# A change to a kernel

A Trainium2 kernel in raw Bass. Each change is traced through the code before it is run; then its result is given, and at the end why.

## The inputs

From the reference program:

~~~python
D_MODEL = 1024
BATCH = 1
SEQ = 512
DEPTH = 1
CTX_LEN = 256
GRID_W = 64
NORM_EPS = 1e-6
A_GROUPS = 8
A_WIDTH = 1024
A_GW = A_WIDTH // A_GROUPS
A_CHUNK = 128
B_HEADS = 8
B_HEAD_DIM = 128
B_WIDTH = B_HEADS * B_HEAD_DIM
B_CHUNK = 64
SHORT_CONV = 3
D_FF = 2816
FFN_CONV = 3
OFF_K = 0
OFF_V = OFF_K + B_WIDTH
OFF_BA = OFF_V + B_WIDTH
OFF_Q = OFF_BA + 4 * B_HEADS
OFF_Z = OFF_Q + B_WIDTH
OFF_U = OFF_Z + B_WIDTH
OFF_AV = OFF_U + A_WIDTH
OFF_GA = OFF_AV + A_WIDTH
OFF_GB = OFF_GA + D_MODEL
IN_COLS = OFF_GB + D_MODEL
STATE_COLS = OFF_Q
_first_inputs = first_inputs
_narrow_inputs = first_inputs
DEPTH_2 = 2
HEAD_DIM = 64
NA_HEADS = 8
NA_WIDTH = NA_HEADS * HEAD_DIM
WIN_R = 8
WIN_C = 16
GQA_Q_HEADS = 8
GQA_KV_HEADS = 2
GQA_GROUP = GQA_Q_HEADS // GQA_KV_HEADS
GQA_WIDTH = GQA_Q_HEADS * HEAD_DIM
GQA_KV_WIDTH = GQA_KV_HEADS * HEAD_DIM
Q_BLOCK = 128
ROPE_THETA = 10000.0
ROT_AXIS = HEAD_DIM // 2
EPS = 1e-6
KV_COLS = 2 * NA_WIDTH + 2 * GQA_KV_WIDTH
def setup_inputs(seed=0):
    out = dict(first_inputs(seed))
    for name, value in second_inputs(seed + 1).items():
        if name != "x":
            out[name + "_2"] = value
    return out
def setup_inputs(seed=0):
    import zlib
    import numpy as np
    out = dict(_drawn_inputs(seed))
    spreads = {}
    factors = {'ctx_2': 8.0,
     'b_ada_2': 8.0,
     'norm_g_2': 8.0,
     'q_norm_a_2': 8.0,
     'k_norm_a_2': 8.0,
     'q_norm_b_2': 8.0,
     'k_norm_b_2': 8.0,
     'rpb_2': 8.0}
    for name, (base, spread) in spreads.items():
        noise = np.random.default_rng([zlib.crc32(name.encode()), seed]).standard_normal(out[name].shape)
        drawn = base * np.exp(spread * noise) if base else spread * noise
        out[name] = jnp.asarray(drawn.astype(out[name].dtype))
    for name, factor in factors.items():
        out[name] = (out[name] * factor).astype(out[name].dtype)
    return out
~~~

## The kernel

This version passes the check below. Parts that the changes do not touch are left out, as marked.

~~~python
from contextlib import ExitStack
import concourse.bass as bass
import numpy as np
from concourse import mybir
F32 = mybir.dt.float32
ACT = mybir.ActivationFunctionType
ALU = mybir.AluOpType
AX_X = mybir.AxisListType.X
P = 128
D = 1024
KT = D // P
SEQ, CTX = 512, 256
TOK = SEQ + CTX
XC, CC = SEQ // P, CTX // P
CH = XC + CC
HEADS = 8
LEVELS = 7
FF = 2816
FT = FF // P
# ... lines 20 to 22 left out
PAIRS = 4
# ... lines 24 to 28 left out
FREE = 1
T_PRE = 0
T_HEAD = T_PRE + 16
# ... lines 32 to 38 left out
L_QK, L_V, L_Z, L_MERGE, L_OUT, L_ALL = 0, 12, 18, 26, 50, 58
# ... lines 40 to 60 left out
def build(nc, a_stream, a_vecs, a_ident, a_con1, a_con2, a_x, a_ctx, a_ctx2, a_wba, a_lnrows, a_ws, a_bs, a_bias,
          a_out, stop=99, a_dbg=None):
    ctx = ExitStack()
    with ctx:
        arena = ctx.enter_context(nc.sbuf_tensor("arena", [P, 53000], F32))
        psum = ctx.enter_context(nc.psum_tensor("psum", [P, 8, 512], F32))
        sems = {}
        def s(name):
            if name not in sems:
                sems[name] = ctx.enter_context(nc.semaphore(name))
            return sems[name]
# ... lines 72 to 94 left out
        H = keep.take(KT, TOK)
        condv = keep.take(2, KT, 2)
        modT = keep.take(48, 2)
# ... lines 98 to 130 left out
        S = hp.take(2, 6, P)
        Vn = hp.take(2, XC, P)
        Vn2, Y = hp.take(2, P), hp.take(2, P)
        z2 = hp.take(SEQ)
# ... lines 135 to 147 left out
        G = fp.take(FT, SEQ)
# ... lines 149 to 152 left out
        kq_at = sp2.at
        KA = sp2.take(PAIRS, TOK)
        ATT = sp2.take(2 * PAIRS, TOK)
        KB = sp2.take(TOK)
        VAt = sp2.take(CH, NAW)
        VBt = sp2.take(CH, P)
        Qs, Ks, Vs = sp2.take(2, TOK), sp2.take(2, TOK), sp2.take(2, CH, P)
        table = sp2.take(2, 14 * GRID_W)
        Pr = arena[:, sqb_at:sqb_at + 3 * TOK].rearrange("p (a b) -> p a b", a=3)
        diag = sp2.take(3, P)
        st = sp2.take(3, 3)
        MG2_AT = sp2.at
        PT = sp2.take(2, CH, SEQ)
        PTc = arena[:, sp2.at:sp2.at + 2 * CC * CTX].rearrange("p (a b c) -> p a b c", a=2, b=CC)
        sp2.take(2 * CC * CTX)
        MG2 = arena[:, MG2_AT:MG2_AT + KT * TOK].rearrange("p (a b) -> p a b", a=KT)
        n2 = Region(MG2_AT, 53000)
        hsq, hrn, rt1, rt2 = n2.take(2, TOK), n2.take(2, TOK), n2.take(SEQ), n2.take(SEQ)
        m2 = Region(MG2_AT + KT * TOK, 53000)
# ... lines 172 to 177 stand in the diff
            return vecs[:, bass.ds(VEC[name] + j, 1)]
        level = con1[:, CON1["level"]:CON1["level"] + LEVELS * 2 * P].rearrange("p (l d c) -> p l d c", l=LEVELS, d=2)
        causal = con1[:, CON1["causal"]:CON1["causal"] + 2 * P].rearrange("p (d c) -> p d c", d=2)
        tri = con1[:, CON1["tri"]:CON1["tri"] + 2 * P].rearrange("p (d c) -> p d c", d=2)
# ... lines 182 to 185 left out
        def tile_of(d, c):
            return 4 * d + c if c < XC else 2 * XC + 2 * d + (c - XC)
# ... lines 188 to 191 left out
        rotT = con2[:, CON2["rot"]:CON2["rot"] + P]
# ... lines 193 to 204 left out
        def before(l, kind):
            done = [(x, k) for x in range(2) for k in range(2)][:2 * l + kind]
# ... lines 207 to 213 left out
        def _(sp):
# ... lines 215 to 217 left out
            with sp.Fori(1, last // RING) as i:
                for t in range(RING):
                    sp.wait_ge(s("used"), RING * i + t - (RING - 1))
                    sp.dma_start(ring[:, t, :], a_stream[RING * i + t]).then_inc(s(f"ring{t}"), 16)
            if stop > 10:
                sp.wait_ge(s("1xo"), KT + FREE)
                sp.dma_start(a_out, X[:, :, 0:SEQ]).then_inc(s("stored"), 16)
                sp.wait_ge(s("stored"), 16)
            if stop <= 10:
                sp.wait_ge(s("end"), 4)
                vs = [flat(X), flat(H)] + ([gA.rearrange("p a b c -> p (a b c)")] if stop == 5 else [])
                at = 0
# ... lines 230 to 233 left out
        def weights(pe, t, i=None, per=0):
            if i is None:
                pe.wait_ge(s(f"ring{t % RING}"), 16 * (t // RING + 1))
            else:
                pe.wait_ge(s(f"ring{t % RING}"), 16 * (t // RING + 1) + (16 * per // RING) * i)
            return ring[:, t % RING, :]
        @block.tensor
        def _(pe):
# ... lines 242 to 245 left out
            def mm(out, lhsT, rhs, start=True, stop=True):
                return pe.matmul(out, lhsT, rhs, start=start, stop=stop, skip_group_check=True)
            def product(t, rhs, bank, ctx_bank=None, i=None, per=0, kt=KT, k0=0, first=True, last=True):
# ... lines 249 to 254 left out
                m.then_inc(s("used"), 1)
            def mods(t, n, bank, which, i=None, per=0, j0=0):
                for j in range(n):
                    w = weights(pe, t + j, i, per)
                    for k in range(KT):
                        m = mm(psum[:, bank, 2 * (j0 + j):2 * (j0 + j) + 2], w[:, k * P:(k + 1) * P], condv[:, which, k, :],
                               k == 0, k == KT - 1)
                    m.then_inc(s("used"), 1)
# ... lines 263 to 272 left out
            with pe.Fori(0, 4) as i:
                pe.wait_ge(s("pre_mod"), i + FREE)
                mods(T_PRE, 4, 0, 0, i, 4)
            norm_sums(0, (1, 2), True)
            pe.wait_ge(s("H"), KT)
            for c in range(CH):
                for k in range(KT):
                    m = mm(psum[:, 3, 32 * c:32 * c + 32], H[:, k, coff(c):coff(c) + P], wba[:, k, :],
# ... lines 281 to 287 left out
            for c in range(CH):
                m = pe.transpose(psum[0:16, 5 + c // 4, (c % 4) * P:(c % 4 + 1) * P], gt[:, 1, c, :], ident)
            m.then_inc(s("gcT"), 1)
            if stop <= 5:
                pe.wait_ge(s("end"), 2)
                pe.nop().then_inc(s("end"), 1)
                return
# ... lines 295 to 301 stand in the diff
                m.then_inc(s("R"), 1)
                product(T_HEAD, H, 0, 1, i, 8)
                pe.wait_ge(s("eR"), i + 1)
                for d in range(2):
                    mm(psum[:, 2 + 3 * d, :].rearrange("p (a b) -> p a b", a=4), ident,
                       causal[:, d, None, :].to_broadcast([P, 4, P]), False, True)
                    m = mm(psum[:, 3, CTX * d:CTX * d + CTX].rearrange("p (a b) -> p a b", a=2), ident,
                           causal[:, d, None, :].to_broadcast([P, 2, P]), False, True)
                m.then_inc(s("Rm"), 1)
                pe.wait_ge(s("ob"), i + FREE)
                product(T_HEAD + 1, H, 4, None, i, 8)
                pe.wait_ge(s("squares"), 2 * i + 1)
                mm(psum[:, 0, :], ones, sqk[:, 0:SEQ])
                mm(psum[:, 1, 0:CTX], ones, sqk[:, SEQ:TOK]).then_inc(s("ssum"), 1)
                product(T_HEAD + 2, H, 6, 7, i, 8)
# ... lines 317 to 331 left out
                for l in range(LEVELS):
# ... lines 333 to 340 left out
                    if l == 0:
# ... lines 342 to 345 left out
                        m.then_inc(s("qk"), 1)
# ... lines 347 to 356 left out
                    if l == 1:
                        pe.wait_ge(s("silu"), 4 * i + 3)
                        pe.wait_ge(s("qke"), 2 * i + 2)
                        for c in range(CH):
                            m = pe.transpose(psum[:, 6 + c // 4, (c % 4) * P:(c % 4 + 1) * P],
                                             sv[:, coff(c):coff(c) + P], ident)
# ... lines 363 to 372 stand in the diff
                        for d in range(2):
# ... lines 374 to 400 stand in the diff
                    for d in range(2):
                        mm(o, S[:, d, walk(d).index(c), :], qg[:, d, c * P:(c + 1) * P], d == 0, False)
                        m = mm(o, Vn[:, d, c, :], QKE[:, d, c * P:(c + 1) * P], False, d == 1)
                m.then_inc(s("O"), 1)
# ... lines 405 to 411 stand in the diff
                    w = weights(pe, T_VA + 4 * hf + q)
                    for kk in range(2):
                        k = 2 * q + kk
                        for tb in range(XC):
                            m = mm(psum[:, 4 * hf + tb, :], H[:, k, tb * P:(tb + 1) * P],
                                   w[:, kk * SEQ:(kk + 1) * SEQ], k == 0, k == KT - 1)
                    m.then_inc(s("used"), 1)
            with pe.Fori(0, 4) as i:
                for j in range(2):
                    pe.wait_ge(s("va"), 4)
                    pe.wait_ge(s("u"), 2 * i + FREE)
                    product(T_U + j, H, j, None, i, 4)
                pe.wait_ge(s("ada_u"), i + FREE)
                mods(T_U + 2, 2, 2, 1, i, 4)
            pe.wait_ge(s("vn"), XC)
# ... lines 427 to 436 left out
            pe.wait_ge(s("ada_u"), 4 + FREE)
            with pe.Fori(0, 8) as i:
                pe.wait_ge(s("mb"), i + FREE)
                product(T_MERGE, OB, 0, None, i, 8)
                product(T_MERGE + 1, H, 1, None, i, 8)
                pe.wait_ge(s("ma"), i + FREE)
                product(T_MERGE + 2, U, 2, None, i, 8)
                product(T_MERGE + 3, H, 3, None, i, 8)
                pe.wait_ge(s("ada_m"), i + FREE)
                mods(T_MERGE + 4, 4, 4, 1, i, 8)
            pe.wait_ge(s("mg"), 8 + FREE)
            with pe.Fori(0, 4) as i:
                for j in range(2):
                    pe.wait_ge(s("xo"), 2 * i + FREE)
                    product(T_OUT + j, MG, 5 + j, None, i, 4)
                pe.wait_ge(s("ada_o"), i + FREE)
                mods(T_OUT + 2, 2, 7, 1, i, 4)
            norm_sums(1, (0, 1), False)
            pe.wait_ge(s("H"), 2 * KT)
            pe.wait_ge(s("ada_o"), 4 + FREE)
# ... lines 457 to 473 left out
            def attention(l, kind):
                t_at, x_at, g_at, o_at, p_at = before(l, kind)
                ts_, n, ends = two_pairs(l), len(tiles(l)), group_ends(l)
                def scores(i, u):
# ... lines 478 to 487 left out
                    if not q:
# ... lines 489 to 492 left out
                        mm(psum[:, bank + 1, 0:CTX], qt, K[:, SEQ:TOK]).then_inc(s("at_sc"), 1)
                    else:
                        mm(psum[:, bank, 0:CTX], qt, K[:, SEQ:TOK]).then_inc(s("at_sc"), 1)
                def transposes(i, u):
# ... lines 497 to 499 left out
                    pe.wait_ge(s("at_ptc"), 2 * n * i + t_at + u + FREE)
                    if not q:
                        pe.wait_ge(s("at_ptx"), 4 * XC * i + xs + x_at + FREE)
# ... lines 503 to 508 left out
                def values(i, u):
                    jj, a, q, _ = ts_[u]
                    xs = sum(1 for x in ts_[:u + 1] if not x[2])
                    pe.wait_ge(s("at_ptc"), 2 * n * i + u + 1 + t_at + FREE)
                    if not q:
                        pe.wait_ge(s("at_ptx"), 4 * XC * i + xs + x_at + FREE)
# ... lines 515 to 518 left out
                    for c in chunks:
                        rhs = PTc[:, a, c - XC, :] if q else PT[:, a, c, :]
                        m = mm(psum[HD * a:HD * a + HD, 6 + q, 0:CTX if q else SEQ], V[:, c, HD * a:HD * a + HD], rhs,
                               c == chunks[0], c == CH - 1)
# ... lines 523 to 531 left out
            for l in range(2):
                wide = l == 0
                T0 = T_B2 + L_ALL * l
                L = f"{l}"
# ... lines 536 to 554 stand in the diff
                        pe.wait_ge(s(L + "hrn"), 8 + j - 1 + FREE)
# ... lines 556 to 578 stand in the diff
                    for kk in range(2):
                        k = 2 * q + kk
                        for c in range(CH):
                            m = mm(psum[:, c, :], H[:, k, c * P:(c + 1) * P], w[:, kk * NAW:(kk + 1) * NAW],
                                   k == 0, k == KT - 1)
                    m.then_inc(s("used"), 1)
                pe.wait_ge(s(L + "va"), CH)
                for kind in range(2):
                    attention(l, kind)
                pe.wait_ge(s("at_att"), before(l, 1)[3] + PAIRS * (2 - l) + FREE)
                with pe.Fori(0, 2) as i:
                    for j in range(4):
                        pe.wait_ge(s(L + "z"), 4 * i + FREE)
                        product(T0 + L_Z + j, H, *(slot2(j) if wide else (slot2(j)[0], None)), i, 4)
                pe.wait_ge(s(L + "z"), 8 + FREE)
                with pe.Fori(0, 2) as i:
                    for j in range(4):
# ... lines 596 to 606 left out
                        m.then_inc(s("used"), 1)
                pe.wait_ge(s(L + "mg"), KT + FREE)
                with pe.Fori(0, 2) as i:
                    for j in range(4):
                        pe.wait_ge(s(L + "xo"), 4 * (2 - l) * i + FREE)
                        product(T0 + L_OUT + j, MG2, *(slot2(j) if wide else (slot2(j)[0], None)), i, 4)
        @block.scalar
        def _(act):
# ... lines 615 to 747 left out
            for hf in range(2):
                act.wait_ge(s("used"), T_VA + 4 * hf + 4)
# ... lines 750 to 758 left out
            act.wait_ge(s("vvar"), XC)
            f(vst[:, 3, :], vst[:, 2, :], ACT.Ln, scale=1.0 / D, bias=vec("eps")).then_inc(s("vroot"), 1)
            act.wait_ge(s("vroot"), 1)
            f(vst[:, 4, :], vst[:, 3, :], ACT.Exp, scale=-0.5).then_inc(s("vroot"), 1)
            with act.Fori(0, 4) as i:
                for j in range(2):
                    act.wait_ge(s("used"), T_U + 4 * i + j + 1)
                    f(U[:, bass.ds(2 * i + j, 1), :], psum[:, j:j + 1, :], ACT.Gelu_apprx_tanh).then_inc(s("u"), 1)
            with act.Fori(0, 8) as i:
                act.wait_ge(s("used"), T_MERGE + 8 * i + 2)
                f(tB, psum[:, 1, :], ACT.Tanh, scale=0.5).then_inc(s("tb"), 1)
                act.wait_ge(s("used"), T_MERGE + 8 * i + 4)
                f(tA, psum[:, 3, :], ACT.Tanh, scale=0.5).then_inc(s("ta"), 1)
            act.wait_ge(s("xo"), 8 + FREE)
# ... lines 773 to 775 left out
            with act.Fori(0, FT // 2) as i:
                for j in range(2):
                    act.wait_ge(s("used"), T_UP + 4 * i + 2 * j + 1)
                    f(cf[:, j, :], psum[:, 2 * j, :], ACT.Identity, scale=vecd("fconv", FT + 2 * i + j),
                      bias=vecd("fbias", 2 * i + j)).then_inc(s("fc"), 1)
                    act.wait_ge(s("ft"), 4 * i + 2 * j + 2)
                    f(gl[:, j, :], cf[:, j, :], ACT.Gelu_apprx_tanh).then_inc(s("fg"), 1)
            act.wait_ge(s("xd"), 8 + FREE)
# ... lines 784 to 787 left out
                act.nop().then_inc(s("end"), 1)
                return
            act.wait_ge(s("xd"), 8 + FREE)
            act.dma_start(con2, a_con2).then_inc(s("b2load"), 16)
# ... lines 792 to 804 stand in the diff
                f(hrn[:, j % 2, SEQ:TOK], psum[:, 5, 0:CTX], ACT.Ln, scale=1.0 / HD, bias=vec("eps"))\
# ... lines 806 to 812 stand in the diff
                def to_att(i, jj):
                    act.wait_ge(s("at_pv"), 2 * (2 - l) * (2 * i + jj + 1) + g_at + FREE)
                    p = PAIRS * kind + 2 * i + jj
                    f(ATT[:, bass.ds(p, 1), 0:SEQ], psum[:, 6:7, :], ACT.Copy, scale=0.5).then_inc(s("at_att"), 1)
                    if l == 0:
                        f(ATT[:, bass.ds(p, 1), SEQ:TOK], psum[:, 7:8, 0:CTX], ACT.Copy, scale=0.5)\
                            .then_inc(s("at_att"), 1)
                with act.Fori(0, 2) as i:
                    at = 2 * n * i + t_at
                    for u in range(2 * n + 3):
                        if u >= 3 and not ts_[u - 3][2]:
                            jj, a, _, b = ts_[u - 3]
                            act.wait_ge(s("at_tr"), at + u - 2 + FREE)
                            act.wait_ge(s("at_pv"), free_after(l, i, u - 3) + g_at + FREE)
                            f(PT[:, a, 0:XC, b * P:(b + 1) * P],
                              psum[:, 4, :].rearrange("p (a b) -> p a b", a=XC), ACT.Copy).then_inc(s("at_ptx"), 1)
                        if u < 2 * n:
                            w = CTX if ts_[u][2] else TOK
                            sc2 = flat(psum[:, 2 * (u % 2):2 * (u % 2) + 2, :])[:, 0:w]
                            act.wait_ge(s("at_mx"), at + u + 1)
                            act.wait_ge(s("at_tr"), at + max(u - 2, 0) + FREE)
                            f(Pr[:, u % 3, 0:w], sc2, ACT.Exp, bias=st[:, 0, u % 3:u % 3 + 1],
# ... lines 835 to 838 left out
            for l in range(2):
                wide = l == 0
                w_ = TOK if wide else SEQ
                T0 = T_B2 + L_ALL * l
                L = f"{l}"
                if l:
                    act.wait_ge(s("0xo"), 2 * KT + FREE)
                norm_act(3 + l, True)
                norm_root(3 + l, (0, 1), True)
                norm_shift(KT * (2 + l), ((0, SEQ, 0), (SEQ, TOK, 1)), adaT[:, 24 * l:24 * l + 8, :])
# ... lines 849 to 857 stand in the diff
                    .then_inc(s(L + "vb"), 1)
                act.wait_ge(s("used"), T0 + L_V + 6)
                for c in range(CH):
# ... lines 861 to 863 left out
                with act.Fori(0, 2) as i:
                    for j in range(4):
                        act.wait_ge(s("used"), T0 + L_Z + 4 * i + j + 1)
                        m = f(ztanh[:, j, 0:SEQ], psum[:, slot2(j)[0], :], ACT.Tanh, scale=0.5)
                        if wide:
                            m = f(ztanh[:, j, SEQ:TOK], psum[:, slot2(j)[1], 0:CTX], ACT.Tanh, scale=0.5)
                        m.then_inc(s(L + "zt"), 1)
                with act.Fori(0, 2) as i:
                    for j in range(4):
                        for g in range(2):
                            act.wait_ge(s("used"), T0 + L_MERGE + 12 * i + 3 * j + g + 1)
                            act.wait_ge(s(L + "mm"), 8 * i + 2 * j + FREE)
                            m = f(tg[:, g, 0:SEQ], psum[:, 2 * g, :], ACT.Tanh, scale=0.5)
                            if wide:
                                m = f(tg[:, g, SEQ:TOK], psum[:, 2 * g + 1, 0:CTX], ACT.Tanh, scale=0.5)
                            m.then_inc(s(L + "tg"), 1)
# ... lines 880 to 887 stand in the diff
            def bc2(v, n):
                return v[:, :, None].to_broadcast([P, n, 2])
            def gain_times_scale(n, gain, scale):
                stt(gmod, scale, 1.0, bc2(gain, KT), ALU.add, ALU.mult).then_inc(s("gmod"), 1)
                dve.wait_ge(s("gmod"), n + 1)
            def norm_scale(n, parts):
                dve.wait_ge(s("rnorm"), n + 1)
                for k in range(KT):
                    for (a, b, j) in parts:
                        m = stt(H[:, k, a:b], X[:, k, a:b], gmod[:, k, j:j + 1], rnorm[:, a:b], ALU.mult, ALU.mult)
# ... lines 898 to 900 left out
            cnd = condv.rearrange("p a k c -> p (a k c)")
            stt(cnd, flat(gt[:, 2])[:, 0:32], 1.0, vec("cond", 0, 32), ALU.add, ALU.mult).then_inc(s("cond"), 1)
            dve.wait_ge(s("cond"), 1)
            ts(cnd, cnd, 0.5, None, ALU.mult).then_inc(s("cond"), 1)
            with dve.Fori(0, 4) as i:
                dve.wait_ge(s("used"), 4 * i + 4)
                tt(modT[:, bass.ds(4 * i, 4), :], psum[:, 0, 0:8].rearrange("p (a b) -> p a b", a=4),
                   vecs[:, bass.ds(VEC["b_mod"] + 4 * i, 4), None].to_broadcast([P, 4, 2]), ALU.add)\
                    .then_inc(s("pre_mod"), 1)
            dve.wait_ge(s("pre_mod"), 4 + FREE)
# ... lines 911 to 924 left out
            tt(gt[:, 10], gt[:, 10], gt[:, 6], ALU.mult).then_inc(s("gs"), 1)
            dve.wait_ge(s("gln"), 1)
            dve.wait_ge(s("gs"), 3)
            tt(gt[:, 10], gt[:, 10], gt[:, 8], ALU.mult).then_inc(s("gs"), 1)
            stt(gt[:, 9], gt[:, 7], 1.0, gt[:, 6], ALU.is_equal, ALU.mult).then_inc(s("gs"), 1)
            dve.wait_ge(s("gs"), 5)
            tt(gt[:, 10], gt[:, 10], gt[:, 9], ALU.add).then_inc(s("gs"), 1)
# ... lines 932 to 960 left out
            with dve.Fori(0, HEADS) as i:
# ... lines 962 to 973 left out
                def silu(j, dst, src):
                    dve.wait_ge(s("tanh"), 4 * i + j + 1)
                    stt(dst, dst, 1.0, src, ALU.add, ALU.mult).then_inc(s("silu"), 1)
# ... lines 977 to 995 left out
                tt(qT, sq, sqq, ALU.mult).then_inc(s("kq"), 1)
                dve.wait_ge(s("ktr"), i + 1)
                dve.tensor_copy(flat(ktok[:, 0:XC, :]), psum[:, 5, :])
                dve.tensor_copy(flat(ktok[:, XC:CH, :]), psum[:, 3, 0:CTX]).then_inc(s("ktok"), 1)
                silu(2, sv, cbv)
                identb = ident[:, None, :].to_broadcast([P, 4, P])
                for l in range(LEVELS):
                    for g in range(3):
                        Tg, Ug = Tm[:, 4 * g:4 * g + 4, :], Um[:, 4 * g:4 * g + 4, :]
                        w = psum[:, 2 * g, :]
                        if l == 0:
                            dve.wait_ge(s("W"), 21 * i + g + 1)
                            tt(Tg, identb, A[:, 4 * g:4 * g + 4, :], ALU.subtract)
                            tt(Ug, identb, w.rearrange("p (a b) -> p a b", a=4), ALU.subtract).then_inc(s("TU"), 1)
# ... lines 1010 to 1015 left out
                    if l == 0:
                        dve.wait_ge(s("qk"), i + 1)
# ... lines 1018 to 1020 left out
                        for d in range(2):
                            tt(qg[:, d, :], qT, eR[:, d, 0:SEQ], ALU.mult).then_inc(s("qg"), 1)
                        head_decays(i + 1)
                for n in range(CH):
                    if n:
                        for d in range(2):
                            c = walk(d)[n]
                            dve.wait_ge(s("X"), 10 * i + 2 * (n - 1) + d + 1)
                            stt(Y[:, d, :], psum[:, 3 * d, 0:P], sc[:, 2, c, d:d + 1], vtok[:, c, :],
                                ALU.mult, ALU.add).then_inc(s("Y"), 1)
                    if n < CH - 1:
                        for d in range(2):
                            c = walk(d)[n]
                            end = coff(c) + (P - 1 if d == 0 else 0)
                            dve.wait_ge(s("D"), 10 * i + 2 * n + d + 1)
                            if n:
                                dve.wait_ge(s("S"), 10 * i + 2 * (n - 1) + d + 1)
                                stt(S[:, d, n + 1, :], S[:, d, n, :], eR[:, d, end:end + 1], psum[:, 3 * d + 2, 0:P],
# ... lines 1039 to 1049 stand in the diff
                dve.wait_ge(s("silu"), 4 * i + 4)
                stt(OB[:, bass.ds(i, 1), :], oo[:, None, :], vec("onorm"), z2[:, None, :], ALU.mult, ALU.mult)\
                    .then_inc(s("ob"), 1)
            dve.wait_ge(s("va"), 8)
            vs2 = vsum.rearrange("p (a b) -> p a b", b=2)
            tt(vst[:, 0, :, None], vs2[:, :, 0:1], vs2[:, :, 1:2], ALU.add).then_inc(s("vm"), 1)
# ... lines 1056 to 1059 left out
            for tb in range(XC):
# ... lines 1061 to 1063 left out
                tt(VA[:, tb, :], VA[:, tb, :], lnrows[:, 0, :], ALU.mult).then_inc(s("vc"), 1)
                dve.wait_ge(s("vc"), 2 * tb + 2)
                tt(VA[:, tb, :], VA[:, tb, :], lnrows[:, 1, :], ALU.add).then_inc(s("vn"), 1)
            def ada(name, t0, per, n, bank, at, i):
                dve.wait_ge(s("used"), t0 + per * i + per)
# ... lines 1069 to 1074 left out
            for g in range(8):
                dve.wait_ge(s("sp"), g + 1)
                tt(U[:, g, :], U[:, g, :], psum[:, 4 + g % 2, :], ALU.mult).then_inc(s("us"), 1)
            with dve.Fori(0, 8) as i:
                dve.wait_ge(s("tb"), i + 1)
                dve.wait_ge(s("mg"), i + FREE)
                stt(mB, tB, 1.0, psum[:, 0, :], ALU.add, ALU.mult).then_inc(s("mb"), 1)
                dve.wait_ge(s("ta"), i + 1)
                stt(mA, tA, 1.0, psum[:, 2, :], ALU.add, ALU.mult).then_inc(s("ma"), 1)
                dve.wait_ge(s("ma"), i + 1 + FREE)
                tt(MG[:, bass.ds(i, 1), :], mA[:, None, :], mB[:, None, :], ALU.add).then_inc(s("mg"), 1)
                ada("ada_m", T_MERGE, 8, 4, 4, 8, i)
            ts(gate, modT[:, 16:24, :], 0.5, None, ALU.mult).then_inc(s("gate"), 1)
            dve.wait_ge(s("gate"), 1)
            gatef = gate.rearrange("p k c -> p (k c)")
            with dve.Fori(0, 4) as i:
                for j in range(2):
                    dve.wait_ge(s("used"), T_OUT + 4 * i + j + 1)
                    stt(X[:, bass.ds(2 * i + j, 1), 0:SEQ], psum[:, 5 + j:6 + j, :], gatef[:, bass.ds(4 * i + 2 * j, 1)],
                        X[:, bass.ds(2 * i + j, 1), 0:SEQ], ALU.mult, ALU.add).then_inc(s("xo"), 1)
# ... lines 1095 to 1097 left out
            with dve.Fori(0, FT // 2) as i:
                for j in range(2):
# ... lines 1100 to 1104 left out
                    stt(c[:, :, 1:n], a[:, :, 0:n - 1], w0, c[:, :, 1:n], ALU.mult, ALU.add).then_inc(s("ft"), 1)
                    dve.wait_ge(s("ft"), 4 * i + 2 * j + 1)
                    stt(c[:, :, 0:n - 1], a[:, :, 1:n], w2, c[:, :, 0:n - 1], ALU.mult, ALU.add).then_inc(s("ft"), 1)
                    dve.wait_ge(s("fg"), 2 * i + j + 1)
                    dve.wait_ge(s("used"), T_UP + 4 * i + 2 * j + 2)
                    tt(G[:, bass.ds(2 * i + j, 1), :], gl[:, j:j + 1, :], psum[:, 2 * j + 1:2 * j + 2, :], ALU.mult)\
                        .then_inc(s("G"), 1)
            dve.tensor_copy(gate, modT[:, 40:48, :]).then_inc(s("gate"), 1)
            dve.wait_ge(s("gate"), 2)
            with dve.Fori(0, 2) as i:
                for j in range(4):
                    dve.wait_ge(s("used"), T_DOWN + 12 * i + 3 * j + 3)
                    stt(X[:, bass.ds(4 * i + j, 1), 0:SEQ], psum[:, 4 + j:5 + j, :], gatef[:, bass.ds(8 * i + 2 * j, 1)],
                        X[:, bass.ds(4 * i + j, 1), 0:SEQ], ALU.mult, ALU.add).then_inc(s("xd"), 1)
            dve.wait_ge(s("rnorm"), 3)
            for k in range(KT):
                stt(X[:, k, 0:SEQ], X[:, k, 0:SEQ], vec("final", k), rnorm[:, 0:SEQ], ALU.mult, ALU.mult)\
                    .then_inc(s("xf"), 1)
            if stop <= 10:
# ... lines 1124 to 1135 stand in the diff
                with dve.Fori(0, 2) as i:
                    at = 2 * n * i + t_at
                    for u in range(2 * n + 3):
                        if u >= 3:
                            _, a, q, b = ts_[u - 3]
                            dst = (PTc[:, a, :, b * P:(b + 1) * P] if q else PT[:, a, XC:CH, b * P:(b + 1) * P])
                            dve.wait_ge(s("at_tr"), at + u - 2 + FREE)
                            dve.wait_ge(s("at_pv"), free_after(l, i, u - 3) + g_at + FREE)
                            dve.tensor_copy(dst, psum[:, 5, 0:CTX].rearrange("p (a b) -> p a b", a=CC))\
                                .then_inc(s("at_ptc"), 1)
                        if 1 <= u <= 2 * n:
                            o = (u - 1) % 3
                            dve.wait_ge(s("at_P"), at + u + FREE)
                            dve.reciprocal(st[:, 2, o:o + 1], st[:, 1, o:o + 1]).then_inc(s("at_ri"), 1)
                            dve.wait_ge(s("at_ri"), at + u)
                            ts(diag[:, o, :], ident, st[:, 2, o:o + 1], None, ALU.mult).then_inc(s("at_diag"), 1)
                        if u < 2 * n:
                            w, o = (CTX if ts_[u][2] else TOK), u % 3
                            sc2 = flat(psum[:, 2 * (u % 2):2 * (u % 2) + 2, :])[:, 0:w]
                            dve.wait_ge(s("at_sc"), at + u + 1)
                            dve.tensor_reduce(st[:, 0, o:o + 1], sc2, AX_X, ALU.max, negate=True)\
                                .then_inc(s("at_mx"), 1)
            for l in range(2):
                wide = l == 0
                T0 = T_B2 + L_ALL * l
# ... lines 1161 to 1163 left out
                else:
                    dve.wait_ge(s("0xo"), 2 * KT + FREE)
                gain_times_scale(2 + l, vec("norm_2", 8 * l, 8), adaT[:, 24 * l + 8:24 * l + 16, :])
                norm_scale(3 + l, ((0, SEQ, 0), (SEQ, TOK, 1)))
                dve.wait_ge(s("b2load"), 32)
                for j in range(2):
# ... lines 1170 to 1183 stand in the diff
                        dve.wait_ge(s(L + "rot"), r + 1)
                        if r:
                            dve.wait_ge(s(L + "rd"), 2 * r)
                        tt(rt1, psum[:, 6, :], sinT, ALU.mult).then_inc(s(L + "rs"), 1)
                        tt(v, v, cosT, ALU.mult).then_inc(s(L + "rd"), 1)
                        dve.wait_ge(s(L + "rd"), 2 * r + 1)
                        dve.wait_ge(s(L + "rs"), r + 1)
                        tt(v, v, rt1, ALU.add).then_inc(s(L + "rd"), 1)
                for kind in range(2):
                    attention(l, kind)
                with dve.Fori(0, 2) as i:
                    for j in range(4):
                        dve.wait_ge(s(L + "zt"), 4 * i + j + 1)
                        zt = ztanh[:, j]
                        m = stt(zt[:, 0:SEQ], zt[:, 0:SEQ], 1.0, psum[:, slot2(j)[0], :], ALU.add, ALU.mult)
# ... lines 1199 to 1204 left out
                        tt(av, av, zt[:, None, 0:w_], ALU.mult).then_inc(s(L + "z"), 1)
                with dve.Fori(0, 2) as i:
                    for j in range(4):
                        n = bass.ds(4 * i + j, 1)
                        dve.wait_ge(s(L + "tg"), 8 * i + 2 * j + 2 + FREE)
                        dve.wait_ge(s("used"), T0 + L_MERGE + 12 * i + 3 * j + 3)
                        dve.wait_ge(s(L + "mg"), 4 * i + j + FREE)
# ... lines 1212 to 1219 left out
                        tt(MG2[:, n, 0:w_], ma2[:, 0:1, 0:w_], ma2[:, 1:2, 0:w_], ALU.add).then_inc(s(L + "mg"), 1)
                ts(gate, adaT[:, 24 * l + 16:24 * l + 24, :], 0.5, None, ALU.mult).then_inc(s("gate"), 1)
                dve.wait_ge(s("gate"), 3 + l)
                with dve.Fori(0, 2) as i:
                    for j in range(4):
                        n = bass.ds(4 * i + j, 1)
                        dve.wait_ge(s("used"), T0 + L_OUT + 4 * i + j + 1)
# ... lines 1227 to 1346 left out
def constants():
# ... lines 1348 to 1350 left out
    for l in range(LEVELS):
        b = 1 << l
        up = ((j // b) % 2 == 0) & (i // b == j // b + 1)
        for d, m in enumerate((up, up.T)):
            at = CON1["level"] + (2 * l + d) * P
# ... lines 1356 to 1369 left out
    rot = np.where((i % 32 < 16) & (j == i + 16), -1.0, 0.0) + np.where((i % 32 >= 16) & (j == i - 16), 1.0, 0.0)
# ... lines 1371 to 1373 left out
def pack_vecs(a):
# ... lines 1375 to 1377 left out
    parts = {
# ... lines 1379 to 1385 left out
        "qk_gain": np.stack([np.tile(a[n][l], 2) for l in range(2)
# ... lines 1387 to 1411 left out
~~~

## The check

Each version is built for the chip and then run in the instruction-level simulator with its race detector on. The run must end, and the outputs must be finite and agree with the reference within bounds. A version can fail by a data race, a semaphore race, a deadlock, NaN or inf, wrong values, a read of memory that it has not written, or a refusal by the build. The simulator fills memory that was never written with NaN and refuses most reads of bytes that still belong to an earlier tile.

## Change 1, to the kernel above

~~~diff
--- before.py
+++ after.py
@@ -172,6 +172,8 @@
         tg = m2.take(2, TOK)
         ma2 = KA[:, 0:2, :]
         ztanh = KA
+        KQ = arena[:, kq_at:kq_at + 12 * TOK].rearrange("p (a b) -> p a b", b=TOK)
+        bqk = [ATT[:, PAIRS + j:PAIRS + j + 1, :] if j < 4 else KB[:, None, :] for j in range(5)]
         def vec(name, j=0, n=1):
             return vecs[:, VEC[name] + j:VEC[name] + j + n]
         def vecd(name, j):
@@ -295,7 +297,6 @@
             pe.wait_ge(s("gates"), 1)
             with pe.Fori(0, HEADS) as i:
                 pe.wait_ge(s("gm"), 2 * i + 2)
-                pe.wait_ge(s("mod_out"), i + FREE)
                 for d in range(2):
                     mm(psum[:, 2 + 3 * d, :], ones[0:16, :], gm[0:16, d, 0:SEQ])
                     m = mm(psum[:, 3, CTX * d:CTX * d + CTX], ones[0:16, :], gm[0:16, d, SEQ:TOK], d == 0)
@@ -363,10 +364,19 @@
                         m.then_inc(s("vtr"), 1)
                 pe.wait_ge(s("TU"), 21 * i + 21)
                 pe.wait_ge(s("vtok"), i + 1)
-                z_w = weights(pe, T_HEAD + 3, i, 8)
-                def z_part(k):
-                    m = mm(psum[:, 7, :], z_w[:, k * P:(k + 1) * P], H[:, k, 0:SEQ], k == 0, k == KT - 1)
-                    if k == KT - 1:
+                def filler(n):
+                    if n < KT:
+                        w = weights(pe, T_HEAD + 3, i, 8)
+                        m = mm(psum[:, 7, :], w[:, n * P:(n + 1) * P], H[:, n, 0:SEQ], n == 0, n == KT - 1)
+                        done = n == KT - 1
+                    else:
+                        j, half = divmod(n - KT, 2)
+                        w = weights(pe, T_HEAD + 4 + j, i, 8)
+                        for k in range(4 * half, 4 * half + 4):
+                            m = mm(psum[:, 6, 2 * j:2 * j + 2], w[:, k * P:(k + 1) * P], condv[:, 0, k, :],
+                                   k == 0, k == KT - 1)
+                        done = half == 1
+                    if done:
                         m.then_inc(s("used"), 1)
                 for n in range(CH):
                     if n:
@@ -374,27 +384,22 @@
                             c = walk(d)[n]
                             pe.wait_ge(s("S"), 10 * i + 2 * (n - 1) + d + 1)
                             mm(psum[:, 3 * d, 0:P], kT[:, coff(c):coff(c) + P], S[:, d, n, :]).then_inc(s("X"), 1)
-                        if n <= 4:
-                            z_part(2 * n - 1)
-                    else:
-                        z_part(0)
-                    if n == CH - 1:
-                        mods(T_HEAD + 4, 2, 2, 0, i, 8)
+                        filler(3 * n - 1)
                     for d in range(2):
                         c = walk(d)[n]
                         if n:
                             pe.wait_ge(s("Y"), 10 * i + 2 * (n - 1) + d + 1)
                         mm(psum[:, 3 * d + 1, 0:P], Tm[:, tile_of(d, c), :],
                            Y[:, d, :] if n else vtok[:, c, :]).then_inc(s("VN"), 1)
-                    if n < 3:
-                        z_part(2 * n + 2)
+                    filler(3 * n)
                     if n < CH - 1:
                         for d in range(2):
                             c = walk(d)[n]
                             pe.wait_ge(s("Vn"), 12 * i + 2 * n + d + 1)
                             mm(psum[:, 3 * d + 2, 0:P], ktok[:, c, :], Vn2[:, d, :]).then_inc(s("D"), 1)
-                mods(T_HEAD + 6, 2, 2, 0, i, 8, 2)
+                        filler(3 * n + 1)
                 pe.wait_ge(s("Vn"), 12 * i + 12)
+                pe.wait_ge(s("mod_out"), i + 1)
                 pe.wait_ge(s("qg"), 2 * i + 2)
                 for c in range(XC):
                     o = psum[:, 6, c * P:(c + 1) * P]
@@ -405,7 +410,6 @@
                 pe.wait_ge(s("osq"), i + 1)
                 mm(psum[:, 4, :], ones, osq).then_inc(s("osum"), 1)
             pe.wait_ge(s("ob"), HEADS + FREE)
-            pe.wait_ge(s("mod_out"), HEADS + FREE)
             pe.wait_ge(s("mixload"), 16 * 4)
             for hf in range(2):
                 for q in range(4):
@@ -536,19 +540,25 @@
                 pe.wait_ge(s("b2load"), 16 * 2)
                 norm_sums(3 + l, (0, 1), True)
                 pe.wait_ge(s("H"), KT * (3 + l))
+                def rotate(r):
+                    pe.wait_ge(s(L + "qk"), 8 + r + 1 + FREE)
+                    if r:
+                        pe.wait_ge(s(L + "rs"), r)
+                    rhs = ATT[:, PAIRS + r, 0:SEQ] if r < 4 else KB[:, 0:SEQ]
+                    mm(psum[:, 6, :], rotT, rhs).then_inc(s(L + "rot"), 1)
                 with pe.Fori(0, 2) as i:
                     for j in range(5):
                         if j < 4:
-                            pe.wait_ge(s(L + "qk"), 4 * i + max(j - 1, 0) + FREE)
+                            pe.wait_ge(s(L + "raw"), 4 * i + max(j - 1, 0) + FREE)
                             product(T0 + j, H, 2 * (j % 2), 2 * (j % 2) + 1, i, 4)
                         if j:
                             pe.wait_ge(s(L + "hsq"), 4 * i + j)
                             pe.wait_ge(s(L + "hrn"), 4 * i + j - 1 + FREE)
                             mm(psum[:, 4, :], halfones, hsq[:, (j - 1) % 2, 0:SEQ])
                             mm(psum[:, 5, 0:CTX], halfones, hsq[:, (j - 1) % 2, SEQ:TOK]).then_inc(s(L + "hsum"), 1)
-                for j in range(7):
+                for j in range(6):
                     if j < 5:
-                        pe.wait_ge(s(L + "qk"), 8 + max(j - 1, 0) + FREE)
+                        pe.wait_ge(s(L + "raw"), 8 + max(j - 1, 0) + FREE)
                         product(T0 + 8 + j, H, 2 * (j % 2), 2 * (j % 2) + 1)
                     if 1 <= j < 6:
                         pe.wait_ge(s(L + "hsq"), 8 + j)
@@ -556,23 +566,18 @@
                         mm(psum[:, 4, :], halfones, hsq[:, (j - 1) % 2, 0:SEQ])
                         mm(psum[:, 5, 0:CTX], halfones, hsq[:, (j - 1) % 2, SEQ:TOK]).then_inc(s(L + "hsum"), 1)
                     if j >= 2:
-                        r = j - 2
-                        pe.wait_ge(s(L + "qk"), 8 + r + 1 + FREE)
-                        if r:
-                            pe.wait_ge(s(L + "rs"), r)
-                        rhs = ATT[:, PAIRS + r, 0:SEQ] if r < 4 else KB[:, 0:SEQ]
-                        mm(psum[:, 6, :], rotT, rhs).then_inc(s(L + "rot"), 1)
+                        rotate(j - 2)
                 w = weights(pe, T0 + L_V + 1)
                 for c in range(CH):
+                    if c == XC:
+                        pe.wait_ge(s(L + "hrn"), 13 + FREE)
                     for k in range(KT):
                         m = mm(psum[:, 7, (c % 4) * P:(c % 4 + 1) * P] if c < 4 else
                                psum[:, 5, (c % 4) * P:(c % 4 + 1) * P], H[:, k, c * P:(c + 1) * P],
                                w[:, k * P:(k + 1) * P], k == 0, k == KT - 1)
-                    if c == 3:
-                        pe.wait_ge(s(L + "hrn"), 13 + FREE)
                 m.then_inc(s("used"), 1)
-                pe.wait_ge(s(L + "qk"), 13 + FREE)
-                pe.wait_ge(s(L + "rs"), 5)
+                rotate(4)
+                pe.wait_ge(s(L + "raw"), 13 + FREE)
                 pe.wait_ge(s(L + "vb"), 1)
                 for q in range(4):
                     w = weights(pe, T0 + L_V + 2 + q)
@@ -792,13 +797,11 @@
             act.dma_start(X[:, :, SEQ:TOK], a_ctx2).then_inc(s("b2load"), 16)
             act.wait_ge(s("b2load"), 32)
             act.wait_ge(s("xf"), KT)
-            def head_norm(L, i, at, j, t0, scale_q):
-                b = 2 * (j % 2)
-                act.wait_ge(s("used"), t0 + j + 1)
+            def head_norm(L, at, j, block_):
+                act.wait_ge(s(L + "raw"), at + j + 1 + FREE)
                 if j >= 2:
                     act.wait_ge(s(L + "hsum"), at + j - 1)
-                f(hsq[:, j % 2, 0:SEQ], psum[:, b, :], ACT.Square)
-                f(hsq[:, j % 2, SEQ:TOK], psum[:, b + 1, 0:CTX], ACT.Square).then_inc(s(L + "hsq"), 1)
+                f(hsq[:, j % 2, None, :], block_, ACT.Square).then_inc(s(L + "hsq"), 1)
                 act.wait_ge(s(L + "hsum"), at + j + 1)
                 act.wait_ge(s(L + "qk"), at + max(j - 1, 0) + FREE)
                 f(hrn[:, j % 2, 0:SEQ], psum[:, 4, :], ACT.Ln, scale=1.0 / HD, bias=vec("eps"))
@@ -806,7 +809,7 @@
                     .then_inc(s(L + "hrn"), 1)
                 act.wait_ge(s(L + "hrn"), at + j + 1 + FREE)
                 f(hrn[:, j % 2, :], hrn[:, j % 2, :], ACT.Exp, scale=-0.5,
-                  bias=scale_q).then_inc(s(L + "hex"), 1)
+                  bias=0.0).then_inc(s(L + "hex"), 1)
             def attention(l, kind):
                 t_at, _, g_at, _, _ = before(l, kind)
                 ts_, n, ends = two_pairs(l), len(tiles(l)), group_ends(l)
@@ -849,9 +852,9 @@
                 act.preload_act_table_set("natural_log_exp_and_others")
                 with act.Fori(0, 2) as i:
                     for j in range(4):
-                        head_norm(L, i, 4 * i, j, T0 + 4 * i, 0.0)
+                        head_norm(L, 4 * i, j, KQ[:, bass.ds(4 * i + j, 1), :])
                 for j in range(5):
-                    head_norm(L, 0, 8, j, T0 + 8, 0.0)
+                    head_norm(L, 8, j, bqk[j])
                 act.wait_ge(s("used"), T0 + L_V + 2)
                 f(VBt[:, 0:XC, :], psum[:, 7, :].rearrange("p (a b) -> p a b", a=XC), ACT.Copy)
                 f(VBt[:, XC:CH, :], psum[:, 5, 0:CTX].rearrange("p (a b) -> p a b", a=CC), ACT.Copy)\
@@ -880,8 +883,8 @@
         @block.vector
         def _(dve):
             for name in (
-                "mod_out", "pre_mod", "ob", "ada_u", "mb", "ma", "ada_m", "mg", "xo", "ada_o", "G", "xd", "at_ptc", "0qk",
-                "0z", "0mm", "0mg", "0xo", "1qk", "1z", "1mm", "1mg", "1xo",
+                "pre_mod", "ob", "ada_u", "mb", "ma", "ada_m", "mg", "xo", "ada_o", "G", "xd", "at_ptc", "0qk",
+                "0z", "0mm", "0mg", "0xo", "1qk", "1z", "1mm", "1mg", "1xo", "0raw", "1raw",
             ):
                 dve.nop().then_inc(s(name), FREE)
             tt, ts, stt = dve.tensor_tensor, dve.tensor_scalar, dve.scalar_tensor_tensor
@@ -1039,11 +1042,11 @@
                                     ALU.mult, ALU.add).then_inc(s("S"), 1)
                             else:
                                 dve.tensor_copy(S[:, d, 1, :], psum[:, 3 * d + 2, 0:P]).then_inc(s("S"), 1)
-                silu(3, z2, psum[:, 7, :])
                 dve.wait_ge(s("used"), T_HEAD + 8 * i + 8)
-                tt(modT[:, bass.ds(4 * i + 16, 4), :], psum[:, 2, 0:8].rearrange("p (a b) -> p a b", a=4),
+                tt(modT[:, bass.ds(4 * i + 16, 4), :], psum[:, 6, 0:8].rearrange("p (a b) -> p a b", a=4),
                    vecs[:, bass.ds(VEC["b_mod"] + 4 * i + 16, 4), None].to_broadcast([P, 4, 2]), ALU.add)\
                     .then_inc(s("mod_out"), 1)
+                silu(3, z2, psum[:, 7, :])
                 dve.wait_ge(s("orn"), i + 1)
                 tt(oo, psum[:, 6, :], orn, ALU.mult).then_inc(s("oo"), 1)
                 dve.wait_ge(s("oo"), i + 1)
@@ -1124,12 +1127,15 @@
                 dve.wait_ge(s("xf"), KT)
                 dve.nop().then_inc(s("end"), 1)
                 return
-            def head_scale(L, i, at, j, dst, gain):
+            def head_raw(L, j, t0, dst):
                 b = 2 * (j % 2)
+                dve.wait_ge(s("used"), t0 + j + 1)
+                dve.tensor_copy(dst[..., 0:SEQ], psum[:, b:b + 1, :])
+                dve.tensor_copy(dst[..., SEQ:TOK], psum[:, b + 1:b + 2, 0:CTX]).then_inc(s(L + "raw"), 1)
+            def head_scale(L, at, j, dst, gain):
                 dve.wait_ge(s(L + "hex"), at + j + 1)
-                stt(dst[..., 0:SEQ], psum[:, b:b + 1, :], gain, hrn[:, j % 2, None, 0:SEQ], ALU.mult, ALU.mult)
-                stt(dst[..., SEQ:TOK], psum[:, b + 1:b + 2, 0:CTX], gain, hrn[:, j % 2, None, SEQ:TOK],
-                    ALU.mult, ALU.mult).then_inc(s(L + "qk"), 1)
+                dve.wait_ge(s(L + "raw"), at + j + 1 + FREE)
+                stt(dst, dst, gain, hrn[:, j % 2, None, :], ALU.mult, ALU.mult).then_inc(s(L + "qk"), 1)
             def attention(l, kind):
                 t_at, _, g_at, _, _ = before(l, kind)
                 ts_, n, ends = two_pairs(l), len(tiles(l)), group_ends(l)
@@ -1170,14 +1176,19 @@
                     g = vec("qk_gain", 4 * l + 1 + j)
                     ts(g, g, HD ** -0.5, None, ALU.mult).then_inc(s(L + "gain"), 1)
                 dve.wait_ge(s(L + "gain"), 2)
-                KQ = arena[:, kq_at:kq_at + 12 * TOK].rearrange("p (a b) -> p a b", b=TOK)
                 with dve.Fori(0, 2) as i:
-                    for j in range(4):
-                        head_scale(L, i, 4 * i, j, KQ[:, bass.ds(4 * i + j, 1), :], vecd("qk_gain", 4 * l + i))
+                    for j in range(5):
+                        if j < 4:
+                            head_raw(L, j, T0 + 4 * i, KQ[:, bass.ds(4 * i + j, 1), :])
+                        if j:
+                            head_scale(L, 4 * i, j - 1, KQ[:, bass.ds(4 * i + j - 1, 1), :], vecd("qk_gain", 4 * l + i))
                 for j in range(6):
+                    if j == 0:
+                        head_raw(L, 0, T0 + 8, bqk[0])
                     if j < 5:
-                        dst = ATT[:, PAIRS + j:PAIRS + j + 1, :] if j < 4 else KB[:, None, :]
-                        head_scale(L, 0, 8, j, dst, vec("qk_gain", 4 * l + (2 if j < 4 else 3)))
+                        if j < 4:
+                            head_raw(L, j + 1, T0 + 8, bqk[j + 1])
+                        head_scale(L, 8, j, bqk[j], vec("qk_gain", 4 * l + (2 if j < 4 else 3)))
                     if j:
                         r = j - 1
                         v = ATT[:, PAIRS + r, 0:SEQ] if r < 4 else KB[:, 0:SEQ]
~~~

### Trace

1. Hunks in the order of the diff.
   - Setup: `KQ` (12·TOK from `kq_at`) and the list `bqk` are defined for all engines.
   - PE head start: the `mod_out` wait is dropped.
   - PE: `z_part` becomes `filler(n)`. z goes to bank 7, mods move from bank 2 to bank 6 columns 0..7, half a weight tile at a time.
   - PE walk: calls `filler(3n-1)`, `filler(3n)`, `filler(3n+1)`; a wait `mod_out >= i+1` is added before the O products; the final `mod_out` wait is dropped.
   - PE block 2: `rotate(r)`; `qk` waits become `raw`; loop of 7 becomes 6; the `hrn` wait moves; `rotate(4)` follows the V product; `rs >= 5` is dropped.
   - ACT: `head_norm` squares from SBUF.
   - DVE: preset list changes; mods read bank 6 before `silu(3)`; new `head_raw`; `head_scale` in place; new loop order.

2. Filler count. n=0 calls 0 and 1. n=1 calls 2, 3, 4. n=2 calls 5, 6, 7. n=3 calls 8, 9, 10. n=4 calls 11, 12, 13. n=5 calls 14 (inside `if n`) and 15; `filler(3 * n + 1)` sits under `if n < CH - 1`. Each index 0..15 occurs once. Indices 0..7 are z, with `used` at 7. Indices 8..15 give j=0..3, halves 0 and 1, with `used` at 9, 11, 13, 15. That makes five increments, T_HEAD+4 to T_HEAD+8, in tile order, so the SP ring count is kept.

3. Does a repeated `weights` wait meet a later ring load? Every call for a tile comes before that tile's `used` increment, and SP refills the slot only after it. The value is still the same.

4. Accumulation in bank 6. For j, k=0 starts and k=7 stops, with matmuls to banks 0..5 in between (3d, 3d+1, 3d+2). By the Trainium skill's PSUM page a start clears bits over its own bank and quadrants only, so those do not disturb bank 6. Starting j=1 clears the bits of j=0, whose group is closed, and keeps its data. z in bank 7 is closed before index 8.

5. Who still reads bank 6 when index 8 writes it? The v transposes filled banks 6 and 7, and `pe.wait_ge(s("vtok"), i + 1)` precedes all fillers. The copy itself is in lines left out, but one count per head covers both banks, and n=3 has also passed `Y` waits that use vtok. After index 15, DVE waits `used >= T_HEAD+8i+8`, reads `psum[:, 6, 0:8]` and raises `mod_out` to i+1. PE waits for that before O writes bank 6. At i=0 the value is 1, at i=7 it is 8; the preset was removed, so no wait is met early.

6. Deadlock there? DVE reaches the mod read after its walk, whose last needs are X and D; PE issues indices 14 and 15 without needing mod_out. `silu(3)` now follows and needs only the z tanh, whose product ends at n=2. No cycle.

7. Removed wait at the next head: R writes banks 2, 5, 3. Last readers are DVE's S reads (banks 2, 5) and Y reads (banks 0, 3), all before `mod_out` on DVE's strict FIFO. PE passed mod_out i+1 in the previous head. Banks 1 and 4 are covered by `Vn >= 12i+12` for the product into bank 1, and by `ob` for bank 4. Bank 7 at `product(T_HEAD + 2, H, 6, 7...)` comes after `ob >= i+FREE`, which follows `silu(3)`. Before T_VA, `ob >= HEADS+FREE` follows both. A hidden wait on mod_out at 9 would hang, but no printed line has one.

8. Block 2, first loop, PE against DVE. Product j writes banks 2(j%2) and +1, last read by `head_raw` of j-2, which is raw count 4i+j-1. The wait is `4i + max(j-1,0) + FREE`. j=2, i=0: count 1 beyond the preset, raw(0). i=1, j=0 waits 4+FREE: all four. DVE reads after `used >= T0+4i+j+1`. Both names "0raw" and "1raw" are in the preset list.

9. In-place data. Raw copies write `KQ[4i+j]`; the second copy increments, the first completes before it by FIFO. ACT's Square waits `raw >= at+j+1+FREE`. `head_scale` overwrites the block after `hex >= at+j+1`; ACT raised hex after waiting on `hsum`, which consumed `hsq`, so the Square had ended. DVE's own read-after-write waits on `raw`. The Vector page warns that same-engine order is not visibility; `dve.wait_ge(s(L + "raw"), at + j + 1 + FREE)` supplies the semaphore.

10. Buffers `hsq` and `hrn`. Slot j%2 of hsq at j>=2 waits hsum at+j-1; at j=0 or 1 of a later trip ACT has already waited hsum at (the previous block's last). hrn at j waits `qk at+max(j-1,0)+FREE`: for j=2 that is scale(0), slot 0; for j=0 all earlier scales.

11. Deadlock in the first loop? DVE order: raw0, raw1, scale0, raw2, scale1, raw3, scale2, scale3. PE order: product0, product1, hsum1, product2, hsum2, product3, hsum3, hsum4. raw2 needs product2, which needs raw0. scale0 needs hsum1, issued before product2. PE's hsum2 needs hsq 2, which needs raw1. All advance.

12. Second loop. DVE j=0: raw0, raw1, scale0. j=1: raw2, scale1, rotation 0. PE j=2: product2 (raw 9), hsum for head 1, then `rotate(0)` needing qk 9. scale1 needs that hsum, already issued. j=3: product3 needs raw 10, rotate(1) needs qk 10 and rs 1. j=5: hsum 13, then rotate(3) with qk 12 and rs 3; DVE's scale4 needs hex 13, fed by that hsum. The V product needs hrn 13 and no rotation. rotate(4) waits qk 13 and rs 4; DVE reaches rs 4 after rot 4. No cycle.

13. V product: c=4,5 write bank 5 after `hrn >= 13+FREE`, the same point as before in effect. ACT copies banks 7 and 5 after `used >= T0+14`, which is index 13's count. VA products write banks 0..5: `raw >= 13+FREE` frees 0..3, hrn frees 4, `vb` frees 5. The old qk 13 wait survives in rotate(4).

14. Dropped `rs >= 5`: can PE overwrite bank 6 while DVE reads rotation 4? VA products do not touch bank 6. The next writer is `values` in bank 6+q, after `at_ptc >= 2*n*i + u + 1 + t_at + FREE`, raised by DVE after its rotation code. This closes it. Reads of the rotated KB by scores depend on lines left out; rs 5 never covered DVE's final add, so dropping it removes no protection there.

15. Overlaps. Raw writes reach KA and ATT earlier than the scaled ones did. For l=1, DVE first waits `0xo >= 2*KT+FREE`, after every merge read. For l=0 they follow `used >= T0+1`, after PE's norm and all block 1 products. PT lies on hsq, hrn and rt1; its first writers need at_tr, fed by DVE's at_diag, after the rotations.

16. Shapes and legality. `bqk[j]` and the KQ slices are [P,1,768]; `hsq[:, j % 2, None, :]` and `hrn[...]` match; the PSUM pieces are [P,1,512] and [P,1,256]. All fp32. The `stt` has two SBUF inputs, both from partition 0. KQ spans KA (4) and ATT (8), 12 blocks. bqk uses ATT 4..7 and KB, with KB taken before.

17. Weighing: no fault was found. The riskiest new access is the mods in bank 6 before O, closed by `pe.wait_ge(s("mod_out"), i + 1)`; next is the in-place scale, closed by hex and raw. Residual risk lies in omitted uses of mod_out. A pass is forecast.

Verdict before the run: it passes the check (chance of passing: 88 in 100).

### Result

The version passed the check.

## Why change 1 passed

A near version failed with a data race:

~~~text
PsumBankConflict: PSUM bank conflict (core 0): DVE READ(psum) and the earlier Activation READ(psum) both use PSUM bank 0, partitions 0-31, and nothing orders them: the earlier instruction is Activation instruction #762 and engine DVE is only synchronized with Activation instructions through #761.
Prior Instruction I-4936 : ACT Activation wait:S[used]>=R[Activation_tmp_4933] out=[dt.float32@arena_set+41471:[[53000, 128], [1, 512]]] in=[dt.float32@psum_set:[[4096, 128], [1, 512]], 0, 1, 0] func=ActivationFunctionType.Square 
Current Instruction I-7129 : DVE TensorCopy out=[dt.float32@arena_set:R[DVE_tmp_7136][[53000, 128], [1, 512]]] in=[dt.float32@psum_set:[[4096, 128], [1, 512]]] 
~~~

From that version to this one (the hunks that bear on the fault; 3 others are left out):

~~~diff
--- before.py
+++ after.py
@@ -173,4 +173,6 @@
         ma2 = KA[:, 0:2, :]
         ztanh = KA
+        KQ = arena[:, kq_at:kq_at + 12 * TOK].rearrange("p (a b) -> p a b", b=TOK)
+        bqk = [ATT[:, PAIRS + j:PAIRS + j + 1, :] if j < 4 else KB[:, None, :] for j in range(5)]
         def vec(name, j=0, n=1):
             return vecs[:, VEC[name] + j:VEC[name] + j + n]
@@ -796,11 +798,9 @@
             act.wait_ge(s("b2load"), 32)
             act.wait_ge(s("xf"), KT)
-            def head_norm(L, i, at, j, t0, scale_q):
-                b = 2 * (j % 2)
-                act.wait_ge(s("used"), t0 + j + 1)
+            def head_norm(L, at, j, block_):
+                act.wait_ge(s(L + "raw"), at + j + 1 + FREE)
                 if j >= 2:
                     act.wait_ge(s(L + "hsum"), at + j - 1)
-                f(hsq[:, j % 2, 0:SEQ], psum[:, b, :], ACT.Square)
-                f(hsq[:, j % 2, SEQ:TOK], psum[:, b + 1, 0:CTX], ACT.Square).then_inc(s(L + "hsq"), 1)
+                f(hsq[:, j % 2, None, :], block_, ACT.Square).then_inc(s(L + "hsq"), 1)
                 act.wait_ge(s(L + "hsum"), at + j + 1)
                 act.wait_ge(s(L + "qk"), at + max(j - 1, 0) + FREE)
@@ -853,7 +853,7 @@
                 with act.Fori(0, 2) as i:
                     for j in range(4):
-                        head_norm(L, i, 4 * i, j, T0 + 4 * i, 0.0)
+                        head_norm(L, 4 * i, j, KQ[:, bass.ds(4 * i + j, 1), :])
                 for j in range(5):
-                    head_norm(L, 0, 8, j, T0 + 8, 0.0)
+                    head_norm(L, 8, j, bqk[j])
                 act.wait_ge(s("used"), T0 + L_V + 2)
                 f(VBt[:, 0:XC, :], psum[:, 7, :].rearrange("p (a b) -> p a b", a=XC), ACT.Copy)
~~~

The easiest place to break was the split of the old scaling in two. `head_raw` now lets DVE read a product's PSUM banks right after `used`. In the near version ACT's `Square` still read the same banks after its own `used` wait, so nothing ordered the two readers. The message names that pair: ACT `Square` I-4936 and DVE `TensorCopy` I-7129, both on bank 0, with DVE synchronized with Activation instructions only through #761 while the Square is #762.

Two reads collide as well. The message applies that rule, and the Trainium skill's PSUM page measures it for ScalarE reads against VectorE reads on one bank and quadrant.

In the passing version ACT waits `act.wait_ge(s(L + "raw"), at + j + 1 + FREE)` and squares `block_`, the SBUF copy, so DVE alone reads the product banks. PE then refills them after its own `raw` wait. The kernel before the change also had both engines reading those banks, but DVE's `head_scale` came after `hex`, which follows `hsum` and so the Square.

The in-place scale holds by the same chain: it waits `hex`, raised only after `hsum` has used the squares. The moved `KQ` and the new list `bqk` let ACT name the same blocks as DVE.

The trace in hindsight. The forecast was right. Steps 8 to 11 decided the tied region: `raw` frees the banks, feeds the Square, and precedes the in-place scale. Step 9 quoted the deciding wait only as order on the SBUF block. No step said that moving the Square to SBUF also removes a second reader of banks 0 to 3, the fault of the near version, and step 17 ranked the mods in bank 6 as riskier.

Step 5 rested partly on the left-out copy behind `vtok`, step 7 on the left-out reader behind `Vn`, and step 15 on left-out waits for `at_diag`. The pass settles, for the simulator, the doubt about hidden `mod_out` waits and the left-out readers of the rotated keys; no chip was run.

To carry over. When a change adds an early copy out of PSUM on one engine, check that every other engine still reading that bank is ordered against the copy or moved to the copied data, since two reads also conflict.
